# A change to a kernel

A Trainium2 kernel in Tile. Each change is traced through the code before it is run; then its result is given, and at the end why.

## The inputs

From the reference program:

~~~python
D_MODEL = 1024
BATCH = 1
SEQ = 1024
DEPTH = 2
CHUNK = 64
N_MIXERS = 2
N_RWKV = (DEPTH + 1) // 2
N_SSM = DEPTH // 2
RWKV_HEAD = 64
RWKV_HEADS = D_MODEL // RWKV_HEAD
DECAY_LORA = 64
AAA_LORA = 64
GATE_LORA = 160
GN_EPS = 64e-5
SSM_GROUP = 16
SSM_GROUPS = D_MODEL // SSM_GROUP
SSM_STATE = 64
D_FF = 4 * D_MODEL
DN_ALPHA = (2.0 * DEPTH) ** 0.25
DN_BETA = (8.0 * DEPTH) ** -0.25
LN_EPS = 1e-5
kernel_name = "rwkv7_s5_interleaved_deepnorm_trunk"
~~~

The reference program's inputs, by name, type and shape:

~~~text
x: float32 [1, 1024, 1024]
ln_g: float32 [4, 1024]
ln_b: float32 [4, 1024]
rw_mu: float32 [1, 6, 1024]
rw_w0: float32 [1, 1024]
rw_w1: float32 [1, 1024, 64]
rw_w2: float32 [1, 64, 1024]
rw_a0: float32 [1, 1024]
rw_a1: float32 [1, 1024, 64]
rw_a2: float32 [1, 64, 1024]
rw_g1: float32 [1, 1024, 160]
rw_g2: float32 [1, 160, 1024]
rw_k_k: float32 [1, 1024]
rw_k_a: float32 [1, 1024]
rw_r_k: float32 [1, 16, 64]
rw_wr: float32 [1, 1024, 1024]
rw_wk: float32 [1, 1024, 1024]
rw_wv: float32 [1, 1024, 1024]
rw_wo: float32 [1, 1024, 1024]
rw_lnx_g: float32 [1, 1024]
rw_lnx_b: float32 [1, 1024]
s5_a_re: float32 [1, 64, 64]
s5_a_im: float32 [1, 64, 64]
s5_log_dt: float32 [1, 64]
s5_b_re: float32 [1, 64, 64, 16]
s5_b_im: float32 [1, 64, 64, 16]
s5_c_re: float32 [1, 64, 16, 64]
s5_c_im: float32 [1, 64, 16, 64]
s5_d: float32 [1, 1024]
s5_w_glu: float32 [1, 1024, 2048]
mlp_w1: float32 [2, 1024, 4096]
mlp_w2: float32 [2, 4096, 1024]
~~~

## The kernel

This version passes the check below. Parts that the changes do not touch are left out, as marked.

~~~python
import math
from contextlib import ExitStack, contextmanager
import concourse.bass as bass
import concourse.tile as tile
from concourse import mybir
from concourse.masks import make_identity
F32 = mybir.dt.float32
F32R = mybir.dt.float32r
AF = mybir.ActivationFunctionType
ALU = mybir.AluOpType
AX = mybir.AxisListType
PSUM = bass.MemoryType.PSUM
DRAM = bass.MemoryType.DRAM
C = 1024
T = 1024
HT = 512
KT = 8
L = 64
KB2 = 2
INS1 = 12
INS2 = 13
VSH = (-1, 2, 2, 4, 64)
INS3 = 12
PACE = None
# ... lines 25 to 27 left out
LNG = (1, 3, 5)
LNT = (2, 5)
TB = 2
LN8R = 400000
MIXR = 100
W0B = 5
ARB = 5
GB = (2, 3, 4)
GV = True
AEN = (0, 0, 0, 0)
SEN = False
KBB = 2
KTB = 4
OB = 2
GTB = 1
LGB = 1
GWT = 'sq'
RK = (6000, 3000, 1000, 2500, 2000, 7000, 2600)
PB = 3
STB = 3
EB = (1, 1, 1, 1, (), 1)
GNG = (0, 0)
XM0 = False
G1L = True
WLG = (3, (), 0, 1)
STO = ()
STE = "scalar"
MIX0R = 1500
LNU = (6,)
VM = ((0, 1, 3), (1, 3))
DECAY = math.exp(-0.5)
ALPHA = math.sqrt(2.0)
GN_EPS = 64e-5
LN_EPS = 1e-5
PV = ["mu0", "mu1", "mu2", "mu3", "mu4", "mu5", "w0", "a0", "k_k", "k_a", "r_k",
      "g0", "g1", "g2", "g3", "b0", "b1", "b2", "b3", "d"]
def trunk(ctx, tc, A):
    nc = tc.nc
    V, S, G, PE, SP = nc.vector, nc.scalar, nc.gpsimd, nc.tensor, nc.sync
    cp = ctx.enter_context(tc.tile_pool(name="cp", bufs=1))
    dr = ctx.enter_context(tc.tile_pool(name="dr", bufs=1, space=DRAM))
    wp = ctx.enter_context(tc.tile_pool(name="wp", bufs=3))
    ap = ctx.enter_context(tc.tile_pool(name="ap", bufs=1))
    tp = ctx.enter_context(tc.tile_pool(name="tp", bufs=2))
    pd = ctx.enter_context(tc.tile_pool(name="pd", bufs=3, space=PSUM))
    pl = ctx.enter_context(tc.tile_pool(name="pl", bufs=1, space=PSUM))
    pa = ctx.enter_context(tc.tile_pool(name="pa", bufs=2, space=PSUM))
    pc = ctx.enter_context(tc.tile_pool(name="pc", bufs=2, space=PSUM))
    @contextmanager
    def rank(base):
        keep = tc.cur_priority
        tc.cur_priority = base
        yield
        tc.cur_priority = keep
    kctx = ctx.enter_context(ExitStack())
    kp = kctx.enter_context(tc.tile_pool(name="kp", bufs=1))
    ident = cp.tile([128, 128], F32, name="ident")
    make_identity(nc, ident)
    pv = cp.tile([128, len(PV), KT], F32, name="pv")
    SP.dma_start(pv, A["pv"])
    pvh = cp.tile([128, 2, KT], F32, name="pvh")
    V.tensor_scalar(pvh, pv[:, 6:8], 0.5, None, op0=ALU.mult)
    kam = cp.tile([128, KT], F32, name="kam")
    V.tensor_scalar(kam, pv[:, PV.index("k_a")], -1.0, 1.0, op0=ALU.mult, op1=ALU.add)
    half = cp.tile([128, 1], F32, name="half")
    V.memset(half, 0.5)
    mum = cp.tile([128, 6, KT], F32, name="mum")
    V.tensor_scalar(mum, pv[:, 0:6], -1.0, 1.0, op0=ALU.mult, op1=ALU.add)
    def vec(n, k):
        i = PV.index(n)
        return pv[:, i, k : k + 1]
    ones_c = cp.tile([128, 128], F32, name="ones_c")
    V.memset(ones_c, 1.0 / C)
    hsel = cp.tile([128, 2], F32, name="hsel")
# ... lines 102 to 104 left out
    rksel = cp.tile([128, KT, 2], F32, name="rksel")
# ... lines 106 to 109 left out
    cmask = kp.tile([128, 8, L], F32, name="cmask")
    V.memset(cmask, 1.0)
    V.memset(cmask[:, :, 0:1], 0.0)
    mhalf = cp.tile([128, 64], F32, name="mhalf")
    V.memset(mhalf, -0.5)
    esum = cp.tile([128, 8], F32, name="esum")
    V.tensor_reduce(esum, ident.rearrange("p (b u) -> p b u", u=16), axis=AX.X, op=ALU.add)
    emask = cp.tile([128, 2], F32, name="emask")
    V.tensor_reduce(emask, esum.rearrange("p (b e) -> p e b", e=2), axis=AX.X, op=ALU.add)
    amask = cp.tile([128, 1, 2, L], F32, name="amask")
    V.memset(amask, 1.0)
    for p0 in (0, 64):
        for j, base in ((0, -1), (1, 0)):
# ... lines 123 to 126 left out
            )
    def split(src, hi, lo, e=None):
        S.copy(hi, src)
        (e or V).tensor_sub(lo, src, hi.bitcast(F32))
    def turn(out, x, idt, upper):
        if upper:
            PE.matmul(out, x, idt, start=True, stop=True)
        else:
            PE.transpose(out, x, idt)
    nw = [0]
    low = {}
    def wload(src, kt, n, key=None):
        step = 512 // n
        out = []
        for k0 in range(0, kt, step):
            kept = low.get((key, k0)) if key else None
            raw = wp.tile([128, step, n], F32, tag="wraw", name="wraw", bufs=2)
            SP.dma_start(raw, src[:, k0 : k0 + step])
            hi = wp.tile([128, step, n], F32R, tag="whi", name="whi")
            lo = wp.tile([128, step, n], F32R, tag="wlo", name="wlo")
            nw[0] += 1
            if kept is not None:
                SP.dma_start(lo.bitcast(F32).rearrange("p k n -> p (k n)"), kept)
                S.copy(hi, raw)
            else:
                split(raw, hi, lo, G if nw[0] % WLG[0] in WLG[1] and WLG[2] <= nw[0] < WLG[3] else V)
                if key:
                    low[key, k0] = dr.tile([128, 512], F32, name=f"low{len(low)}")
                    SP.dma_start(low[key, k0], lo.bitcast(F32).rearrange("p k n -> p (k n)"))
            out += [(hi[:, k], lo[:, k]) for k in range(step)]
        return out
    bulk, hops = [], []
    ST = getattr(nc, STE)
    def mmb(p, w, x, **kw):
        bulk.append((PE.matmul(p, w, x, **kw).ins, x.shape[-1]))
    def mm3(p, whi, wlo, xh, xl, first, last):
        mmb(p, whi, xh, start=first, stop=False)
        mmb(p, whi, xl, start=False, stop=False)
        mmb(p, wlo, xh, start=False, stop=last)
    def pace(first, pauses, step):
        at, lim = 0, []
# ... lines 168 to 173 left out
        for ins, n in bulk:
            while j + 1 < len(lim) and lim[j + 1][0] <= done:
                j += 1
            if j >= 0 and done < at:
                tc.add_manual_dep(ins, lim[j][1], mybir.DependencyInfo(
                    mybir.DependencyClass.NoSync, mybir.DependencyReason.DATA), reason="pace")
            done += n
    def dense(p, w, xs):
        n = len(xs)
        for k in range(n):
            mm3(p, w[k][0], w[k][1], xs[k][0], xs[k][1], k == 0, k == n - 1)
    def optile(H, hl):
        if H == 1:
            return sp.tile([128, HT], F32R, tag="oB" + hl, name="oB" + hl, bufs=8)
        return ap.tile([128, HT], F32R, tag="oA" + hl, name="oA" + hl, bufs=8)
    def operand(src, H=0, e=None):
        h, l = optile(H, "h"), optile(H, "l")
        split(src, h, l, e)
        return h, l
    def psd():
        return pd.tile([128, HT], F32, tag="d", name="d")
    names = ["r", "k", "sg", "a", "g", "y"]
    scr = {n: dr.tile([C, T], F32, name="s_" + n) for n in names}
    scr["v"] = dr.tile([T, C], F32, name="s_v")
    carry_p = cp.tile([128, 3], F32, name="carry_p")
    pick = cp.tile([128, 2, 128], F32, name="pick")
    for j in range(2):
        V.tensor_copy(pick[:, j].rearrange("p (q n) -> p q n", q=4),
                      ident[:, 64 * j : 64 * j + 32].unsqueeze(1).broadcast_to([128, 4, 32]))
    def rwkv_proj(H):
        t0 = H * HT
        xs = []
        def wraw(nm, k0):
            w = wp.tile([128, 4, 128], F32, tag="wraw", name="wsc", bufs=2)
            SP.dma_start(w, A[nm][:, k0 : k0 + 4])
            return w
        first = []
        for k in range(KT):
            t = ap.tile([128, HT + 1], F32, tag="xs", name="xs", bufs=8)
# ... lines 213 to 220 left out
        def spare(tag, n, bufs, pool=kp):
            t = pool.tile([128, n, HT], F32R, tag=tag, name="oS", bufs=bufs)
            return [t[:, k] for k in range(n)]
        def spare0():
            t = spare("vsa", 2, 2) + spare("vsa", 2, 2)
            for _ in range(4):
                t += spare("kbt", 1, KTB)
            t += [stash[:, k, l] for k in (1, 2, 3) for l in range(2)]
            t += spare("o", 1, OB) + spare("o", 1, OB)
            return [(t[2 * k], t[2 * k + 1]) for k in range(KT)]
        def mixes(j, dst=None):
            for k in range(KT):
                m = tp.tile([128, HT], F32, tag="m", name="m")
# ... lines 234 to 236 left out
                else:
                    m2 = tp.tile([128, HT], F32, tag="ev", name="m2", bufs=3)
# ... lines 239 to 257 left out
        def scaled(nm, parts):
            p = psd()
            n = 128 // len(parts)
            for k0 in range(0, KT, 4):
                w = first.pop(0) if first else wraw(nm, k0)
                for q, m in enumerate(parts):
                    wq = w[:, :, q * n : q * n + n]
                    G.tensor_mul(wq, wq, m[:, k0 : k0 + 4].unsqueeze(2).broadcast_to([128, 4, n]))
                hi = wp.tile([128, 4, 128], F32R, tag="whi", name="whi")
                lo = wp.tile([128, 4, 128], F32R, tag="wlo", name="wlo")
                split(w, hi, lo)
                for k in range(4):
                    mm3(p, hi[:, k], lo[:, k], xo[k0 + k][0], xo[k0 + k][1], k0 + k == 0, k0 + k == KT - 1)
            return p
        def shifted(nm, ci, js):
            p1 = scaled(nm, [mum[:, j] for j in js])
            p2 = scaled(nm, [pv[:, j] for j in js])
            e = tp.tile([128, HT], F32, tag="ev", name="e2", bufs=3)
            S.copy(e, p2)
            hd = tp.tile([128, HT], F32, tag="ev", name="hd", bufs=3)
# ... lines 278 to 284 left out
        def half_sigmoid(t):
            S.activation(t, t, AF.Identity, bias=half, scale=0.5)
        hd = shifted("wa1", 0, (1, 4))
        S.activation(hd[0:64], hd[0:64], AF.Tanh)
        if H == 0:
            stash = ap.tile([128, 2 * KB2, 2, HT], F32R, tag="q", name="stash", bufs=1)
# ... lines 291 to 295 left out
        def gate_c():
            p = scaled("g1c", [mum[:, 5], pv[:, 5]])
            e = tp.tile([128, HT], F32, tag="ev", name="e2", bufs=3)
            S.copy(e, p)
            p = psd()
            PE.matmul(p, pick[:, 0], e, start=True, stop=False, skip_group_check=True)
            PE.matmul(p[:, 1:], pick[:, 1], e[:, 0 : HT - 1], start=False, stop=H == 0, skip_group_check=True)
            if H == 0:
                V.tensor_copy(carry_p[:, 2:3], e[:, HT - 1 :])
            else:
                PE.matmul(p[:, 0:1], pick[:, 1], carry_p[:, 2:3], start=False, stop=True, skip_group_check=True)
            hd = tp.tile([128, HT], F32, tag="ev", name="hd", bufs=3)
# ... lines 308 to 312 left out
        def gate_a():
            hd = shifted("g1a", 1, (5,))
            S.activation(hd, hd, AF.Tanh, scale=0.5)
            half_sigmoid(hd)
            split(hd, *gx)
        for f in ((gate_a, gate_c) if G1L else (gate_c, gate_a)):
            f()
        def store_out(out, n, e):
            (ST if out in STO else SP).dma_start(scr[out][n * 128 : (n + 1) * 128, t0 : t0 + HT], e)
        w2, wg = [None], [None, None]
        def rates(n):
# ... lines 324 to 330 left out
            for j, out in ((0, "sg"), (1, "a")):
                e = tp.tile([128, HT], F32, tag="ev", name="ev", bufs=3)
# ... lines 333 to 335 left out
        def gate(n):
            if n % 4 == 0:
                wg[0] = wload(A["g2a"][:, n // 4], 4, 128, f"g2a{n}")
                rawb = wp.tile([128, 512], F32, tag="wraw", name="w2raw", bufs=2)
                SP.dma_start(rawb, A["g2b"][:, n * 128 : n * 128 + 512])
                wg[1] = wp.tile([128, 512], F32R, tag="whi", name="w2st")
# ... lines 342 to 347 left out
            e = tp.tile([128, HT], F32, tag="ev", name="ev", bufs=3)
            S.copy(e, p)
            store_out("g", n, e)
        def square(wn, out, xm, n):
            p = psd()
            dense(p, wload(A[wn][n], KT, 128, f"{wn}{n}"), xm)
            e = tp.tile([128, HT], F32, tag="ev", name="ev", bufs=3)
            S.copy(e, p)
            store_out(out, n, e)
# ... lines 357 to 386 left out
        for cb in range(4):
# ... lines 388 to 400 left out
            for h in range(2):
                e = tp.tile([128, 2, 256], F32, tag="ev", name="evv", bufs=3)
# ... lines 403 to 409 left out
    NC, NP = 4, 4
# ... lines 411 to 415 left out
    def elem(m):
        D = Unit()
        D.m, D.H, D.q, D.t0 = m, m // 4, m % 2, (m // 2) * 256
        D.KB, D.AR, D.o, D.vsa = [], [], {}, {}
        D.bo = kp.tile([128, NC, NP], F32, tag="bo", name="bo", bufs=3)
        D.PL = kp.tile([128, NC, NP], F32, tag="PL", name="PL", bufs=3)
        for j in range(2):
            n0 = 4 * D.q + 2 * j
            ld = {}
            for nm in ("k", "sg", "a", "r"):
                t = kp.tile([128, 512], F32, tag="ld" + nm, name="ld" + nm, bufs=EB[3] if nm in EB[4] else 1)
# ... lines 427 to 430 left out
            def v3(t):
                return t.rearrange("p (c l) -> p c l", l=L)
            def per(i):
                return slice(256 * i, 256 * i + 256)
            def ci(t):
                return t[:, :, 2 * j : 2 * j + 2].rearrange("p c i -> p i c")
            sq = kp.tile([128, HT], F32, tag="sq", name="sq", bufs=EB[0])
            kk = kp.tile([128, HT], F32, tag="kk", name="kk", bufs=EB[1])
# ... lines 439 to 441 left out
            ps = pa.tile([128, HT], F32, tag="a", name="pss")
            for tt in range(4):
                PE.matmul(ps[:, tt * 2 : tt * 2 + 2], sq[:, tt * 128 : (tt + 1) * 128], hsel, start=True, stop=True)
            rn = kp.tile([128, 8], F32, tag="rn", name="rn", bufs=2)
# ... lines 446 to 449 left out
            pn = pa.tile([128, HT], F32, tag="a", name="pn")
# ... lines 451 to 454 left out
            E = kp.tile([128, 8, L + 1], F32, tag="E", name="E", bufs=EB[5])
# ... lines 456 to 459 left out
            kf = kp.tile([128, HT], F32, tag="kf", name="kf", bufs=EB[2])
# ... lines 461 to 464 left out
            ar = kp.tile([128, 8, 2, L], F32, tag="AR", name="AR", bufs=ARB)
            kb = kp.tile([128, 8, 2, L], F32, tag="KB", name="KB", bufs=KBB)
# ... lines 467 to 474 left out
            pb = pa.tile([128, HT], F32, tag="a", name="pb")
# ... lines 476 to 484 left out
    def amat(D):
        shp = [128, 2, NC, NP, 2, L]
        if D.m in (1, 3, 5):
            at = ap.tile(shp, F32, tag="q", name="AT2", bufs=1)
        else:
            at = kp.tile(shp, F32, tag="AT", name="AT", bufs=1)
        D.at = at
        for j in range(2):
            for c2 in range(2):
                pp = [pa.tile([128, 2, 2, 128], F32, tag="a", name="pA") for h in range(2)]
# ... lines 495 to 504 left out
    def kbtrans(D):
        D.kbt = {}
        for j in range(2):
            for c2 in range(2):
                p = pc.tile([128, 2, 2, 128], F32, tag="c", name="pT")
                for cc in range(2):
                    for i in range(2):
                        PE.transpose(p[:, cc, i], D.KB[j][:, 4 * i + 2 * c2 + cc].rearrange("p j l -> p (j l)"), ident)
                t = kp.tile([128, 2, 2, 128], F32, tag="kbt", name="kbt", bufs=KTB)
                S.copy(t, p)
                D.kbt[j, c2] = t
    def invert(D):
        at = D.at
        xa = kp.tile([128, 32, 32], F32, tag="xa", name="xa", bufs=1)
        x1 = kp.tile([128, 2, 16, 32], F32, tag="x1", name="x1", bufs=1)
        tmp = x1[:, 0].rearrange("p u j -> p (u j)")
        blk = x1[:, 1]
        xh = pl.tile([128, HT], F32, tag="l", name="xh")
        xv = xh.rearrange("p (t j) -> p t j", t=32)
        xt = kp.tile([128, 16, L], F32, tag="XT", name="XT", bufs=2)
# ... lines 525 to 545 left out
        pv1 = pl2 = pl.tile([128, HT], F32, tag="l", name="pv1").rearrange("p (u j) -> p u j", u=16)
# ... lines 547 to 568 left out
    def pct(name):
        return pc.tile([128, HT], F32, tag="c", name=name)[:, 0:256].rearrange("p (i v) -> p i v", i=NP)
    def chain(D, half):
        q, AR, at, xt = D.q, D.AR, D.at, D.xt
        if half == 0:
            hops.append([])
        vsa = kp.tile([128, 2, 2, NP, 64], F32, tag="vsa", name="vsa", bufs=2)
# ... lines 576 to 581 left out
        if st is None:
            st = kp.tile([128, NP, 64], F32, tag="st", name="st", bufs=STB)
            V.memset(st, 0.0)
        o = kp.tile([128, 2, NP, 64], F32, tag="o", name="o", bufs=OB)
        for cl in range(2):
            c = 2 * half + cl
            hop = []
            def arc(i, k):
                return AR[i // 2][:, 4 * (i % 2) + c, k]
# ... lines 591 to 595 left out
            R = o[:, cl]
# ... lines 597 to 606 left out
            stn = kp.tile([128, NP, 64], F32, tag="st", name="st", bufs=STB)
# ... lines 608 to 620 left out
    def gnorm(D, half):
        def gwt(shape, name):
            if D.m < 4:
                return tp.tile(shape, F32, tag="la", name=name, bufs=2)
            return kp.tile(shape, F32, tag=GWT, name=name, bufs=1)
        q, o, vsa = D.q, D.o[half], D.vsa[half]
        t0 = D.t0 + half * 128
        og = o.rearrange("p c i v -> p (c i) v")
        bc = [128, 8, 64]
        sm = kp.tile([128, 8], F32, tag="sm", name="sm", bufs=2)
        V.tensor_reduce(sm, og, axis=AX.X, op=ALU.add)
        V.tensor_scalar(sm, sm, 1.0 / 64, None, op0=ALU.mult)
        (G if GNG[0] else V).tensor_sub(og, og, sm.unsqueeze(2).broadcast_to(bc))
        sq = gwt([128, 8, 64], "osq")
        S.activation(sq, og, AF.Square)
        vr = kp.tile([128, 8], F32, tag="sm", name="vr", bufs=2)
        V.tensor_reduce(vr, sq, axis=AX.X, op=ALU.add)
        V.tensor_scalar(vr, vr, 1.0 / 64, GN_EPS, op0=ALU.mult, op1=ALU.add)
        G.tensor_tensor(vr, vr, mhalf[:, 0:8], op=ALU.pow)
        (G if GNG[1] else V).tensor_mul(og, og, vr.unsqueeze(2).broadcast_to(bc))
        vt = gwt([128, 2, NP, 64], "vt")
        if half == 0:
            D.lg = kp.tile([128, 2, 256], F32, tag="lg", name="lg", bufs=LGB)
            for h in range(2):
                for j in range(2):
                    fs = slice(q * 512 + h * 256, q * 512 + h * 256 + 256)
                    SP.dma_start(D.lg[64 * (1 - h) : 64 * (1 - h) + 64, j], A["lnx"][j : j + 1, fs].broadcast_to([64, 256]))
        lg = D.lg
        for h in range(2):
            hs = slice(64 * (1 - h), 64 * (1 - h) + 64)
            G.tensor_mul(vt[hs], vsa[hs, :, h],
                         D.bo[hs, 2 * half : 2 * half + 2].unsqueeze(3).broadcast_to([64, 2, NP, 64]))
        o2 = o.rearrange("p c i v -> p c (i v)")
        v2 = vt.rearrange("p c i v -> p c (i v)")
        G.tensor_add(v2, v2, lg[:, 1:2].broadcast_to([128, 2, 256]))
        G.tensor_mul(o2, o2, lg[:, 0:1].broadcast_to([128, 2, 256]))
        G.tensor_add(o, o, vt)
        rows = slice(q * 512, q * 512 + 512)
        gt = kp.tile([128, NP, 128], F32, tag="gt", name="gt", bufs=GTB)
        SP.dma_start(gt, scr["g"][rows, t0 : t0 + 128].rearrange("(i p) t -> p i t", p=128))
        p = pc.tile([128, HT], F32, tag="c", name="py").rearrange("p (u h c l) -> p u h c l", u=2, h=2, c=2)
        for u in range(2):
            for c in range(2):
                PE.transpose(p[:, u, :, c], o[:, c, 2 * u : 2 * u + 2].rearrange("p i v -> p (i v)"), ident)
        V.tensor_mul(gt, gt, p.rearrange("p u h c l -> p (u h) (c l)"))
        SP.dma_start(scr["y"][rows, t0 : t0 + 128].rearrange("(i p) t -> p i t", p=128), gt)
    def run(gen):
        for _ in gen:
            pass
# ... lines 670 to 721 left out
    def htile(H):
        if H == 0:
            return ap.tile([128, HT + 1], F32, tag="xs", name="hA", bufs=8)[:, 0:HT]
        return sp.tile([128, HT], F32, tag="hB", name="hB", bufs=8)
    def layer_norm(h, gi, H, split_out=True):
        g, b = f"g{gi}", f"b{gi}"
        def lt(name, tag="la"):
            return tp.tile([128, HT], F32, tag=tag, name=name, bufs=2)
        def plt(name):
            return pl.tile([128, HT], F32, tag="l", name=name)
        a, b2 = lt("sa"), lt("sb")
        G.tensor_add(a, h[0], h[1])
        G.tensor_add(a, a, h[2])
        V.tensor_add(b2, h[3], h[4])
        for t in h[5:7]:
            V.tensor_add(b2, b2, t)
        V.tensor_add(a, a, b2)
        pm = plt("pm")
        PE.matmul(pm, ones_c, a, start=True, stop=False)
        PE.matmul(pm, ones_c, h[7], start=False, stop=True)
        for t in h:
            V.tensor_sub(t, t, pm)
        sa = [lt("sq0"), lt("sq1")]
        for k, t in enumerate(h):
            if k < 2:
                S.activation(sa[k], t, AF.Square)
            else:
                q = lt("sq", "m")
                S.activation(q, t, AF.Square)
                (G if k % 2 else V).tensor_add(sa[k % 2], sa[k % 2], q)
        pq = plt("pq")
        for t in range(4):
            for j in range(2):
                PE.matmul(pq[:, t : t + 1], sa[j][:, t * 128 : (t + 1) * 128], ones_c[:, 0:1], start=j == 0, stop=j == 1)
        rs = tp.tile([128, 4], F32, tag="rs", name="rs")
        V.tensor_scalar(rs, pq[:, 0:4], LN_EPS, None, op0=ALU.add)
        G.tensor_tensor(rs, rs, mhalf[:, 0:4], op=ALU.pow)
        rb = lt("rb").rearrange("p (t n) -> p t n", t=4)
        S.copy(rb, rs.unsqueeze(2).broadcast_to([128, 4, 128]))
        pr = plt("pr")
        for t in range(4):
            PE.transpose(pr[:, t * 128 : (t + 1) * 128], rb[:, t], ident)
        ops = []
        for k, t in enumerate(h):
            V.tensor_mul(t, t, pr)
            S.activation(t, t, AF.Identity, bias=vec(b, k), scale=vec(g, k))
            if split_out:
                ops.append(operand(t, H, G if k in LNG else V))
        return ops
    def last_norm(h, gi, c):
        g, b = f"g{gi}", f"b{gi}"
        HW = HT // 2
        cs = slice(HW * c, HW * c + HW)
        hc = [t[:, cs] for t in h]
        ab = tp.tile([128, 2, HW], F32, tag="la", name="sab", bufs=2)
# ... lines 777 to 781 left out
        pm = pl.tile([128, HT], F32, tag="l", name="pm")[:, 0:HW]
# ... lines 783 to 785 left out
        sab = tp.tile([128, 2, HW], F32, tag="la", name="sq01", bufs=2)
        for k, t in enumerate(hc):
# ... lines 788 to 790 left out
            else:
                q = tp.tile([128, HT], F32, tag="m", name="sq")[:, 0:HW]
                S.activation(q, t, AF.Square)
                (G if k in LNT else V).tensor_add(sab[:, int(k in LNT)], sab[:, int(k in LNT)], q)
        pq = pl.tile([128, HT], F32, tag="l", name="pq")
# ... lines 796 to 798 left out
        rs = tp.tile([128, 4], F32, tag="rs", name="rs")[:, 0:2]
        V.tensor_scalar(rs, pq[:, 0:2], LN_EPS, None, op0=ALU.add)
        G.tensor_tensor(rs, rs, mhalf[:, 0:2], op=ALU.pow)
        rb = tp.tile([128, 4, 128], F32, tag="la", name="rb", bufs=2)
        S.copy(rb[:, 0:2], rs.unsqueeze(2).broadcast_to([128, 2, 128]))
        pr = pl.tile([128, HT], F32, tag="l", name="pr")
# ... lines 805 to 813 left out
    def yload(H):
        ys = []
        for k in range(KT):
            y = tp.tile([128, HT], F32, tag="m", name="yl")
            SP.dma_start(y, scr["y"][k * 128 : (k + 1) * 128, H * HT : (H + 1) * HT])
            ys.append(operand(y, H))
        return ys
    def wo(H):
        t0 = H * HT
        ys = yload(H)
        hs = []
        for n in range(KT):
            p = psd()
            dense(p, wload(A["wo"][n], KT, 128), ys)
            h = htile(H)
            SP.dma_start(h, A["xT"][n * 128 : (n + 1) * 128, t0 : t0 + HT])
            V.scalar_tensor_tensor(h, h, ALPHA, p, op0=ALU.mult, op1=ALU.add)
            hs.append(h)
        return hs
    def mlp(i, H, h, xo):
        nb = 32 // KB2
        nw = 512 // KB2
        qs = {}
        def up(b):
            qs[b] = []
            for n in range(KB2):
                p = psd()
                dense(p, wload(A["mw1"][i, b * KB2 + n], KT, 128), xo)
                r = tp.tile([128, HT], F32, tag="ev", name="rl", bufs=3)
                S.activation(r, p, AF.Relu)
                G.tensor_mul(r, r, r)
                qt = qbuf[:, n + KB2 * (b % 2)]
                split(r, qt[:, 0], qt[:, 1])
                qs[b].append((qt[:, 0], qt[:, 1]))
        def down(b, cs=slice(0, HT)):
            for n2 in range(C // nw):
                w = wload(A["mw2"][i, b, n2], KB2, nw)
                for n in range(nw // 128):
                    p = psd()[:, cs]
                    dense(p, [(x[:, n * 128 : (n + 1) * 128], y[:, n * 128 : (n + 1) * 128]) for x, y in w],
                          [(x[:, cs], y[:, cs]) for x, y in qs[b]])
                    z = h[n2 * (nw // 128) + n][:, cs]
                    if b == 0:
                        V.scalar_tensor_tensor(z, z, ALPHA, p, op0=ALU.mult, op1=ALU.add)
                    else:
                        V.tensor_add(z, z, p)
        up(0)
        last = TB if i == 1 and H == 1 else 0
        for b in range(nb - last):
            if b + 1 < nb:
                up(b + 1)
            down(b)
            yield
        if last:
            for b in range(nb - last + 1, nb):
                up(b)
            for c in range(2):
                for b in range(nb - last, nb):
                    down(b, slice(256 * c, 256 * c + 256))
                yield
    def glu(H, h):
        ys = yload(H)
        for n in range(KT):
            p1, p2 = psd(), psd()
            dense(p2, wload(A["glu"][KT + n], KT, 128), ys)
            s = tp.tile([128, HT], F32, tag="ev", name="sgl", bufs=3)
            S.activation(s, p2, AF.Tanh, scale=0.5)
            G.tensor_scalar(s, s, 0.5, 0.5, op0=ALU.mult, op1=ALU.add)
            dense(p1, wload(A["glu"][n], KT, 128), ys)
            V.tensor_mul(s, s, p1)
            V.scalar_tensor_tensor(h[n], h[n], ALPHA, s, op0=ALU.mult, op1=ALU.add)
    SL = 8
    NSC = HT // SL
    tT = dr.tile([KT, 128, 2, 512], F32, name="tT")
    tB = dr.tile([KT, 128, 4, 2, 128], F32, name="tB")
    tC = dr.tile([KT, 128, 4, 2, 128], F32, name="tC")
    def s5_tables():
        n = [0]
        def t32():
            n[0] += 1
            return pp.tile([128, 32], F32, name=f"q{n[0]}")
        pw = pp.tile([128, 9, 2, 32], F32, name="pw")
# ... lines 896 to 904 left out
        MG = 12582912.0
# ... lines 906 to 912 left out
        V.tensor_scalar(th, th, 0.5, None, op0=ALU.mult)
# ... lines 914 to 916 left out
        V.tensor_scalar(cs, cs, math.pi, None, op0=ALU.min)
# ... lines 918 to 920 left out
        V.tensor_scalar(tq, tq, 2.0, None, op0=ALU.mult)
# ... lines 922 to 962 left out
        kpad = pp.tile([128, 16, 16, 4], F32, name="kpad")
        G.memset(kpad, 0.0)
        for f in range(KT):
            gs = slice(4 * f, 4 * f + 4)
            bc = pp.tile([128, 2, 2, 4, 16], F32, tag="bc", name="bc", bufs=1)
            SP.dma_start(bc, A["s5bc"][f])
            bb = pp.tile([128, 2, 4, 16], F32, tag="bb", name="bb", bufs=1)
            tw = pp.tile([128, 4, 9, 16], F32, tag="tw", name="tw", bufs=1)
# ... lines 971 to 979 left out
            ca = pp.tile([128, 4, 2, 9, 16], F32, tag="ca", name="ca", bufs=1)
            bp = pp.tile([128, 4, 2, 8, 16], F32, tag="bp", name="bp", bufs=1)
            def expand(out, src, npow, neg):
                sh4 = [128, 4, npow, 16]
                pr_ = pw[:, 0:npow, 0, gs].rearrange("p j g -> p g j").unsqueeze(3).broadcast_to(sh4)
                pi_ = pw[:, 0:npow, 1, gs].rearrange("p j g -> p g j").unsqueeze(3).broadcast_to(sh4)
                sr = src[0].unsqueeze(2).broadcast_to(sh4)
                si = src[1].unsqueeze(2).broadcast_to(sh4)
                w = tw[:, :, 0:npow]
                G.tensor_mul(out[0], pr_, sr)
                V.tensor_mul(w, pi_, si)
                V.tensor_sub(out[0], out[0], w)
                G.tensor_mul(out[1], pr_, si)
                V.tensor_mul(w, pi_, sr)
                V.tensor_add(out[1], out[1], w)
                if neg:
                    V.tensor_scalar(out[1], out[1], -1.0, None, op0=ALU.mult)
            expand((ca[:, :, 0], ca[:, :, 1]), (bc[:, 1, 0], bc[:, 1, 1]), 9, True)
            expand((bp[:, :, 0], bp[:, :, 1]), (bb[:, 0], bb[:, 1]), 8, False)
            SP.dma_start(tC[f], ca[:, :, :, 1:9].rearrange("p g r t c -> p g r (t c)"))
            p = pa.tile([128, 4, 128], F32, tag="a", name="pk")
            for g2 in range(4):
# ... lines 1002 to 1006 left out
            for par in range(2):
                ps_ = slice(64 * par, 64 * par + 16)
                S.copy(kpad[ps_, 8:].rearrange("p t c g -> p g (t c)"), p[ps_])
            tv = tT[f].rearrange("(s c) two n -> two c s n", c=16)
            for par in range(2):
                src = kpad[64 * par : 64 * par + 16, 1:9].rearrange("p t c g -> p (t c g)")
                SP.dma_start(tv[par], bass.AP(src.tensor, src.offset, [src.ap[0], (64, SL), src.ap[1]]))
            bs = pp.tile([128, 4, 2, 128], F32, tag="bs", name="bs", bufs=1)
            for hf in range(2):
                p = pa.tile([128, 2, 2, 128], F32, tag="a", name="pb2")
# ... lines 1017 to 1022 left out
    def s5(H, h):
        hb = s5p.tile([128, 32, 2, NSC + 1], F32, tag="hb", name="hb", bufs=1)
        if H == 0:
            V.memset(hb[:, :, :, 0:1], 0.0)
        else:
            V.tensor_copy(hb[:, :, :, 0], carry[0])
        ug = []
        for f2 in range(4):
            u1 = s5p.tile([128, 8, SL, 16], F32, tag="u1", name="u1", bufs=2)
            for s2 in range(2):
                p = pa.tile([128, 4, 128], F32, tag="a", name="pu1")
                for j in range(2):
                    src = h[2 * f2 + j].rearrange("p (c s) -> p c s", s=SL)
                    for s in range(4):
                        turn(p[64 * j : 64 * j + 64, s], src[:, :, SL - 1 - 4 * s2 - s], ident, j)
                S.copy(u1[:, :, 4 * s2 : 4 * s2 + 4].rearrange("p g s c -> p s g c"),
                       p.rearrange("p s (g c) -> p s g c", g=8))
            for j in range(2):
                f = 2 * f2 + j
                ps_ = slice(64 * j, 64 * j + 64)
                p = pc.tile([128, HT], F32, tag="c", name="pu2").rearrange("p (g n) -> p g n", g=8)
                for g in range(8):
                    PE.transpose(p[:, g], u1[ps_, g].rearrange("p s c -> p (s c)"), ident[ps_, ps_])
                u = s5p.tile([128, 8, NSC], F32, tag="ug", name="ug", bufs=8)
                S.copy(u, p)
                ug.append(u)
                tb = s5p.tile([128, 4, 2, 128], F32, tag="tab", name="tb", bufs=4)
                SP.dma_start(tb, tB[f])
                p = pa.tile([128, 4, 2, NSC], F32, tag="a", name="pbu")
                for g2 in range(4):
                    for ri in range(2):
                        for par in range(2):
                            qs = slice(64 * par, 64 * par + 64)
                            PE.matmul(p[qs, g2, ri], tb[:, g2, ri, qs], u[:, 2 * g2 + par], start=True, stop=True)
                S.copy(hb[:, 4 * f : 4 * f + 4, :, 1:], p)
        def advance(dst, src, l):
            n = len(range(*dst.indices(NSC + 1)))
            for e, g0, g1 in ((V, 0, 16), (G, 16, 32)) if n > 16 else ((V, 0, 32),):
                shp = [128, g1 - g0, 2, n]
                t1, t2 = (s5p.tile([128, 1024], F32, tag="u1", name=nm, bufs=2)[:, 0 : (g1 - g0) * 2 * n].rearrange(
                    "p (g r n) -> p g r n", g=g1 - g0, r=2) for nm in ("t1", "t2"))
                x = hb[:, g0:g1, :, src]
                e.tensor_mul(t1, x, aw[:, l, g0:g1].unsqueeze(3).broadcast_to(shp))
                for ri in range(2):
                    e.tensor_mul(t2[:, :, ri], x[:, :, 1 - ri],
                                 bw[:, l, g0:g1, ri : ri + 1].broadcast_to([128, g1 - g0, n]))
                e.tensor_add(t1, t1, t2)
                y = hb[:, g0:g1, :, dst]
                e.tensor_add(y, y, t1)
# ... lines 1072 to 1079 left out
        if H == 0:
            carry[0] = sp.tile([128, 32, 2], F32, tag="cy", name="cy", bufs=1)
            V.tensor_copy(carry[0], hb[:, :, :, NSC])
        for f2 in range(4):
            y1 = s5p.tile([128, SL, 4, 2, 16], F32, tag="u1", name="y1", bufs=2)
            tabs = []
            for f in (2 * f2, 2 * f2 + 1):
                tt = s5p.tile([128, 2, 512], F32, tag="tab", name="tt", bufs=4)
                SP.dma_start(tt, tT[f])
                tcm = s5p.tile([128, 4, 2, 128], F32, tag="tab", name="tcm", bufs=4)
                SP.dma_start(tcm, tC[f])
                tabs.append((f, tt.rearrange("p two (n g) -> p two g n", g=4), tcm))
            for par in range(2):
                qs = slice(64 * par, 64 * par + 64)
                p = pc.tile([128, HT], F32, tag="c", name="py").rearrange("p (g n) -> p g n", g=4)
                for g2 in range(4):
                    for j, (f, tv, tcm) in enumerate(tabs):
                        PE.matmul(p[64 * j : 64 * j + 64, g2], ug[f][:, 2 * g2 + par], tv[:, par, g2],
                                  start=g2 == 0, stop=False, skip_group_check=True)
                for g2 in range(4):
                    for ri in range(2):
                        for j, (f, tv, tcm) in enumerate(tabs):
                            PE.matmul(p[64 * j : 64 * j + 64, g2], hb[qs, 4 * f + g2, ri, 0:NSC], tcm[qs, g2, ri],
                                      start=False, stop=ri == 1, skip_group_check=True)
                S.copy(y1[:, :, :, par].rearrange("p t g c -> p g t c"), p.rearrange("p g (t c) -> p g t c", t=SL))
            for j in range(2):
                f = 2 * f2 + j
                js = slice(64 * j, 64 * j + 64)
                p = pa.tile([128, SL, NSC], F32, tag="a", name="pyt")
                for t in range(SL):
                    PE.transpose(p[:, t], y1[js, t].rearrange("p g r c -> p (g r c)"), ident[js, js])
                y = s5p.tile([128, HT], F32, tag="yg", name="yg", bufs=1)
                V.scalar_tensor_tensor(y.rearrange("p (c t) -> p t c", t=SL), h[f].rearrange("p (c t) -> p t c", t=SL),
                                       vec("d", f), p, op0=ALU.mult, op1=ALU.add)
                S.activation(y, y, AF.Gelu_apprx_tanh)
                SP.dma_start(scr["y"][f * 128 : (f + 1) * 128, H * HT : (H + 1) * HT], y)
    def store(H, h):
        for k in range(KT):
            SP.dma_start(A["out"][k * 128 : (k + 1) * 128, H * HT : (H + 1) * HT], h[k])
    core()
    kctx.close()
    sp = ctx.enter_context(tc.tile_pool(name="sp", bufs=1))
    aw = sp.tile([128, 4, 32, 2], F32, name="aw")
    bw = sp.tile([128, 4, 32, 2], F32, name="bw")
    qbuf = ap.tile([128, 2 * KB2, 2, HT], F32R, tag="q", name="qbuf", bufs=1)
    tc.cur_priority = 200000
    hA, xo = first_out
# ... lines 1127 to 1129 left out
    hB = wo(1)
# ... lines 1131 to 1133 left out
    with tc.tile_pool(name="pp", bufs=1) as pp:
        with rank(S5R):
            s5_tables()
    s5p = ctx.enter_context(tc.tile_pool(name="s5p", bufs=1))
    with rank(99000):
        layer_norm(hA, 1, 0, False)
    with rank(99300):
        s5(0, hA)
    mb = mlp(0, 1, hB, xoB)
    for _ in range(INS3):
# ... lines 1144 to 1148 left out
    with rank(99000):
        layer_norm(hB, 1, 1, False)
    with rank(99400):
        s5(1, hB)
    ma = mlp(1, 0, hA, xo)
    for _ in range(INS2):
# ... lines 1155 to 1181 left out
    def blocks(w, n, kt=KT):
        return w.reshape(kt, 128, w.shape[1] // n, n).transpose(2, 1, 0, 3)
    for nm in ("wr", "wk"):
        out[nm] = blocks(g["rw_" + nm][0], 128)
    def gperm(w):
        return w.reshape(-1, 2, 2, 2, 2, 64)[:, :, :, :, ::-1].transpose(0, 1, 2, 4, 3, 5).reshape(-1, C)
    out["wo"] = blocks(gperm(g["rw_wo"][0].T).T, 128)
    def hperm(w):
        return w.reshape(-1, 2, 4, 2, 64).transpose(0, 1, 3, 2, 4).reshape(-1, C)
# ... lines 1191 to 1204 left out
    def states(a):
        return a.reshape((32, 2, 64) + a.shape[2:]).transpose((1, 2, 0) + tuple(range(3, a.ndim + 1))).reshape((128, 32) + a.shape[2:])
# ... lines 1207 to 1209 left out
    bc = np.stack([np.stack([states(g["s5_b_re"][0]), states(g["s5_b_im"][0])]),
                   np.stack([states(g["s5_c_re"][0].transpose(0, 2, 1)), states(g["s5_c_im"][0].transpose(0, 2, 1))])])
    out["s5bc"] = bc.reshape(2, 2, 128, KT, 4, 16).transpose(3, 2, 0, 1, 4, 5)
    return {n: np.ascontiguousarray(a) for n, a in out.items()}
def kernel(**inputs):
# ... lines 1215 to 1219 left out
    aps = {n[3:-5]: nc.dram_tensor(n, a.shape, mybir.dt.from_np(a.dtype), kind="ExternalInput").ap()
           for n, a in arrays.items()}
    aps["out"] = nc.dram_tensor("out_0_dram", (C, T), F32, kind="ExternalOutput").ap()
# ... lines 1223 to 1227 left out
~~~

## The check

Each version is built for the chip and then run in the instruction-level simulator with its race detector on. The run must end, and the outputs must be finite and agree with the reference within bounds. A version can fail by a data race, a semaphore race, a deadlock, NaN or inf, wrong values, a read of memory that it has not written, or a refusal by the build. The simulator fills memory that was never written with NaN and refuses most reads of bytes that still belong to an earlier tile. Tile gives a tile its slot at its first write; tiles of one tag take their slots in the order in which the code first writes them, while other ready work may be reordered; a deadlock over slots is found when the kernel is built. The race detector takes semaphore waits and drains, with what follows from them, as order. Queue order serves between TensorE's matmuls and transposes, except in the row-tile case below; on another engine it does not order a compute instruction's write after an earlier compute instruction's read, whatever the distance. It also counts as data races, when nothing orders them, two engines on one PSUM bank and 32-partition quadrant, reads included; two matmuls from different row tiles of one tiling mode into one bank and quadrant; and two Pool instructions in which different Q7 cores both read or both write the same 16 partitions, the cores being counted from each operand's start partition. A wait on an engine's compute instruction covers its earlier compute instructions. Most reads of SBUF or PSUM bytes last written under another tensor's name are refused, padding included.

## Change 1, to the kernel above

~~~diff
--- before.py
+++ after.py
@@ -28,6 +28,8 @@
 LNG = (1, 3, 5)
 LNT = (2, 5)
 TB = 2
+TBF = 4
+UF = 4
 LN8R = 400000
 MIXR = 100
 W0B = 5
@@ -196,10 +198,6 @@
     scr = {n: dr.tile([C, T], F32, name="s_" + n) for n in names}
     scr["v"] = dr.tile([T, C], F32, name="s_v")
     carry_p = cp.tile([128, 3], F32, name="carry_p")
-    pick = cp.tile([128, 2, 128], F32, name="pick")
-    for j in range(2):
-        V.tensor_copy(pick[:, j].rearrange("p (q n) -> p q n", q=4),
-                      ident[:, 64 * j : 64 * j + 32].unsqueeze(1).broadcast_to([128, 4, 32]))
     def rwkv_proj(H):
         t0 = H * HT
         xs = []
@@ -209,7 +207,7 @@
             return w
         first = []
         for k in range(KT):
-            t = ap.tile([128, HT + 1], F32, tag="xs", name="xs", bufs=8)
+            t = ap.tile([128, HT + 1], F32, tag="xs", name="xs", bufs=9)
             if H == 0:
                 V.memset(t[:, 0:1], 0.0)
                 SP.dma_start(t[:, 1:], A["xT"][k * 128 : (k + 1) * 128, 0:HT])
@@ -297,6 +295,10 @@
             p = scaled("g1c", [mum[:, 5], pv[:, 5]])
             e = tp.tile([128, HT], F32, tag="ev", name="e2", bufs=3)
             S.copy(e, p)
+            pick = wp.tile([128, 2, 128], F32, tag="wraw", name="pick", bufs=2)
+            for j in range(2):
+                V.tensor_copy(pick[:, j].rearrange("p (q n) -> p q n", q=4),
+                              ident[:, 64 * j : 64 * j + 32].unsqueeze(1).broadcast_to([128, 4, 32]))
             p = psd()
             PE.matmul(p, pick[:, 0], e, start=True, stop=False, skip_group_check=True)
             PE.matmul(p[:, 1:], pick[:, 1], e[:, 0 : HT - 1], start=False, stop=H == 0, skip_group_check=True)
@@ -721,9 +723,9 @@
             gnorm(last, 1)
     def htile(H):
         if H == 0:
-            return ap.tile([128, HT + 1], F32, tag="xs", name="hA", bufs=8)[:, 0:HT]
-        return sp.tile([128, HT], F32, tag="hB", name="hB", bufs=8)
-    def layer_norm(h, gi, H, split_out=True):
+            return ap.tile([128, HT + 1], F32, tag="xs", name="hA", bufs=9)[:, 0:HT]
+        return sp.tile([128, HT], F32, tag="hB", name="hB", bufs=9)
+    def layer_norm(h, gi, H, split_out=True, steps=False):
         g, b = f"g{gi}", f"b{gi}"
         def lt(name, tag="la"):
             return tp.tile([128, HT], F32, tag=tag, name=name, bufs=2)
@@ -764,6 +766,12 @@
         ops = []
         for k, t in enumerate(h):
             V.tensor_mul(t, t, pr)
+            if steps:
+                h[k] = htile(H)
+                S.activation(h[k].rearrange("p (s c) -> p s c", s=SL), t.rearrange("p (c s) -> p s c", s=SL),
+                             AF.Identity, bias=vec(b, k), scale=vec(g, k))
+                SP.dma_start(tH[H, k], h[k])
+                continue
             S.activation(t, t, AF.Identity, bias=vec(b, k), scale=vec(g, k))
             if split_out:
                 ops.append(operand(t, H, G if k in LNG else V))
@@ -872,7 +880,13 @@
                     down(b, slice(256 * c, 256 * c + 256))
                 yield
     def glu(H, h):
-        ys = yload(H)
+        ys = []
+        for k in range(KT):
+            y = tp.tile([128, HT], F32, tag="m", name="yl")
+            SP.dma_start(y, tY[H, k])
+            V.scalar_tensor_tensor(y, h[k], vec("d", k), y, op0=ALU.mult, op1=ALU.add)
+            S.activation(y, y, AF.Gelu_apprx_tanh)
+            ys.append(operand(y, H))
         for n in range(KT):
             p1, p2 = psd(), psd()
             dense(p2, wload(A["glu"][KT + n], KT, 128), ys)
@@ -881,10 +895,15 @@
             G.tensor_scalar(s, s, 0.5, 0.5, op0=ALU.mult, op1=ALU.add)
             dense(p1, wload(A["glu"][n], KT, 128), ys)
             V.tensor_mul(s, s, p1)
-            V.scalar_tensor_tensor(h[n], h[n], ALPHA, s, op0=ALU.mult, op1=ALU.add)
+            z = htile(H)
+            V.scalar_tensor_tensor(z.rearrange("p (c s) -> p s c", s=SL), h[n].rearrange("p (s c) -> p s c", s=SL), ALPHA,
+                                   s.rearrange("p (s c) -> p s c", s=SL), op0=ALU.mult, op1=ALU.add)
+            h[n] = z
     SL = 8
     NSC = HT // SL
-    tT = dr.tile([KT, 128, 2, 512], F32, name="tT")
+    tT = dr.tile([128, 2, KT, 4, 128], F32, name="tT")
+    tH = dr.tile([2, KT, 128, HT], F32, name="tH")
+    tY = dr.tile([2, KT, 128, HT], F32, name="tY")
     tB = dr.tile([KT, 128, 4, 2, 128], F32, name="tB")
     tC = dr.tile([KT, 128, 4, 2, 128], F32, name="tC")
     def s5_tables():
@@ -960,7 +979,10 @@
         V.tensor_mul(tq, nr, li)
         V.tensor_sub(ci, ci, tq)
         V.tensor_mul(ci, ci, den)
-        kpad = pp.tile([128, 16, 16, 4], F32, name="kpad")
+        pwr = pp.tile([128, 8, 2, 32], F32, name="pwr")
+        for j in range(8):
+            S.copy(pwr[:, j], pw[:, 7 - j])
+        kpad = pp.tile([128, TBF, 4, 16, 16], F32, name="kpad")
         G.memset(kpad, 0.0)
         for f in range(KT):
             gs = slice(4 * f, 4 * f + 4)
@@ -979,7 +1001,7 @@
             V.tensor_add(bb[:, 1], bb[:, 1], w3)
             ca = pp.tile([128, 4, 2, 9, 16], F32, tag="ca", name="ca", bufs=1)
             bp = pp.tile([128, 4, 2, 8, 16], F32, tag="bp", name="bp", bufs=1)
-            def expand(out, src, npow, neg):
+            def expand(out, src, pw, npow, neg):
                 sh4 = [128, 4, npow, 16]
                 pr_ = pw[:, 0:npow, 0, gs].rearrange("p j g -> p g j").unsqueeze(3).broadcast_to(sh4)
                 pi_ = pw[:, 0:npow, 1, gs].rearrange("p j g -> p g j").unsqueeze(3).broadcast_to(sh4)
@@ -994,8 +1016,8 @@
                 V.tensor_add(out[1], out[1], w)
                 if neg:
                     V.tensor_scalar(out[1], out[1], -1.0, None, op0=ALU.mult)
-            expand((ca[:, :, 0], ca[:, :, 1]), (bc[:, 1, 0], bc[:, 1, 1]), 9, True)
-            expand((bp[:, :, 0], bp[:, :, 1]), (bb[:, 0], bb[:, 1]), 8, False)
+            expand((ca[:, :, 0], ca[:, :, 1]), (bc[:, 1, 0], bc[:, 1, 1]), pw, 9, True)
+            expand((bp[:, :, 0], bp[:, :, 1]), (bb[:, 0], bb[:, 1]), pwr, 8, False)
             SP.dma_start(tC[f], ca[:, :, :, 1:9].rearrange("p g r t c -> p g r (t c)"))
             p = pa.tile([128, 4, 128], F32, tag="a", name="pk")
             for g2 in range(4):
@@ -1006,11 +1028,13 @@
                                   ca[ps_, g2, ri, 0:8].rearrange("p t c -> p (t c)"), start=ri == 0, stop=ri == 1)
             for par in range(2):
                 ps_ = slice(64 * par, 64 * par + 16)
-                S.copy(kpad[ps_, 8:].rearrange("p t c g -> p g (t c)"), p[ps_])
-            tv = tT[f].rearrange("(s c) two n -> two c s n", c=16)
-            for par in range(2):
-                src = kpad[64 * par : 64 * par + 16, 1:9].rearrange("p t c g -> p (t c g)")
-                SP.dma_start(tv[par], bass.AP(src.tensor, src.offset, [src.ap[0], (64, SL), src.ap[1]]))
+                S.copy(kpad[ps_, f % TBF, :, 8:].rearrange("p g t c -> p g (t c)"), p[ps_])
+            if f % TBF == TBF - 1:
+                for par in range(2):
+                    for s in range(SL):
+                        SP.dma_start(
+                            tT[16 * s : 16 * s + 16, par, f - TBF + 1 : f + 1].rearrange("c f g n -> c (f g) n"),
+                            kpad[64 * par : 64 * par + 16, :, :, 8 - s : 16 - s].rearrange("c f g t e -> c (f g) (t e)"))
             bs = pp.tile([128, 4, 2, 128], F32, tag="bs", name="bs", bufs=1)
             for hf in range(2):
                 p = pa.tile([128, 2, 2, 128], F32, tag="a", name="pb2")
@@ -1027,34 +1051,22 @@
         else:
             V.tensor_copy(hb[:, :, :, 0], carry[0])
         ug = []
-        for f2 in range(4):
-            u1 = s5p.tile([128, 8, SL, 16], F32, tag="u1", name="u1", bufs=2)
-            for s2 in range(2):
-                p = pa.tile([128, 4, 128], F32, tag="a", name="pu1")
-                for j in range(2):
-                    src = h[2 * f2 + j].rearrange("p (c s) -> p c s", s=SL)
-                    for s in range(4):
-                        turn(p[64 * j : 64 * j + 64, s], src[:, :, SL - 1 - 4 * s2 - s], ident, j)
-                S.copy(u1[:, :, 4 * s2 : 4 * s2 + 4].rearrange("p g s c -> p s g c"),
-                       p.rearrange("p s (g c) -> p s g c", g=8))
-            for j in range(2):
-                f = 2 * f2 + j
-                ps_ = slice(64 * j, 64 * j + 64)
-                p = pc.tile([128, HT], F32, tag="c", name="pu2").rearrange("p (g n) -> p g n", g=8)
-                for g in range(8):
-                    PE.transpose(p[:, g], u1[ps_, g].rearrange("p s c -> p (s c)"), ident[ps_, ps_])
-                u = s5p.tile([128, 8, NSC], F32, tag="ug", name="ug", bufs=8)
-                S.copy(u, p)
-                ug.append(u)
-                tb = s5p.tile([128, 4, 2, 128], F32, tag="tab", name="tb", bufs=4)
-                SP.dma_start(tb, tB[f])
-                p = pa.tile([128, 4, 2, NSC], F32, tag="a", name="pbu")
-                for g2 in range(4):
-                    for ri in range(2):
-                        for par in range(2):
-                            qs = slice(64 * par, 64 * par + 64)
-                            PE.matmul(p[qs, g2, ri], tb[:, g2, ri, qs], u[:, 2 * g2 + par], start=True, stop=True)
-                S.copy(hb[:, 4 * f : 4 * f + 4, :, 1:], p)
+        for f in range(KT):
+            if f % UF == 0:
+                u = s5p.tile([128, 8 * UF, NSC], F32, tag="ug", name="ug", bufs=KT // UF)
+                for s in range(SL):
+                    SP.dma_start(u[16 * s : 16 * s + 16],
+                                 tH[H, f : f + UF, :, NSC * s : NSC * s + NSC].rearrange("f (g c) n -> c (f g) n", g=8))
+            ug.append(u[:, 8 * (f % UF) : 8 * (f % UF) + 8])
+            tb = s5p.tile([128, 4, 2, 128], F32, tag="tab", name="tb", bufs=4)
+            SP.dma_start(tb, tB[f])
+            p = pa.tile([128, 4, 2, NSC], F32, tag="a", name="pbu")
+            for g2 in range(4):
+                for ri in range(2):
+                    for par in range(2):
+                        qs = slice(64 * par, 64 * par + 64)
+                        PE.matmul(p[qs, g2, ri], tb[:, g2, ri, qs], ug[f][:, 2 * g2 + par], start=True, stop=True)
+            S.copy(hb[:, 4 * f : 4 * f + 4, :, 1:], p)
         def advance(dst, src, l):
             n = len(range(*dst.indices(NSC + 1)))
             for e, g0, g1 in ((V, 0, 16), (G, 16, 32)) if n > 16 else ((V, 0, 32),):
@@ -1080,39 +1092,27 @@
         if H == 0:
             carry[0] = sp.tile([128, 32, 2], F32, tag="cy", name="cy", bufs=1)
             V.tensor_copy(carry[0], hb[:, :, :, NSC])
-        for f2 in range(4):
-            y1 = s5p.tile([128, SL, 4, 2, 16], F32, tag="u1", name="y1", bufs=2)
-            tabs = []
-            for f in (2 * f2, 2 * f2 + 1):
-                tt = s5p.tile([128, 2, 512], F32, tag="tab", name="tt", bufs=4)
-                SP.dma_start(tt, tT[f])
-                tcm = s5p.tile([128, 4, 2, 128], F32, tag="tab", name="tcm", bufs=4)
-                SP.dma_start(tcm, tC[f])
-                tabs.append((f, tt.rearrange("p two (n g) -> p two g n", g=4), tcm))
-            for par in range(2):
-                qs = slice(64 * par, 64 * par + 64)
-                p = pc.tile([128, HT], F32, tag="c", name="py").rearrange("p (g n) -> p g n", g=4)
-                for g2 in range(4):
-                    for j, (f, tv, tcm) in enumerate(tabs):
-                        PE.matmul(p[64 * j : 64 * j + 64, g2], ug[f][:, 2 * g2 + par], tv[:, par, g2],
-                                  start=g2 == 0, stop=False, skip_group_check=True)
-                for g2 in range(4):
-                    for ri in range(2):
-                        for j, (f, tv, tcm) in enumerate(tabs):
-                            PE.matmul(p[64 * j : 64 * j + 64, g2], hb[qs, 4 * f + g2, ri, 0:NSC], tcm[qs, g2, ri],
-                                      start=False, stop=ri == 1, skip_group_check=True)
-                S.copy(y1[:, :, :, par].rearrange("p t g c -> p g t c"), p.rearrange("p g (t c) -> p g t c", t=SL))
-            for j in range(2):
-                f = 2 * f2 + j
-                js = slice(64 * j, 64 * j + 64)
-                p = pa.tile([128, SL, NSC], F32, tag="a", name="pyt")
-                for t in range(SL):
-                    PE.transpose(p[:, t], y1[js, t].rearrange("p g r c -> p (g r c)"), ident[js, js])
-                y = s5p.tile([128, HT], F32, tag="yg", name="yg", bufs=1)
-                V.scalar_tensor_tensor(y.rearrange("p (c t) -> p t c", t=SL), h[f].rearrange("p (c t) -> p t c", t=SL),
-                                       vec("d", f), p, op0=ALU.mult, op1=ALU.add)
-                S.activation(y, y, AF.Gelu_apprx_tanh)
-                SP.dma_start(scr["y"][f * 128 : (f + 1) * 128, H * HT : (H + 1) * HT], y)
+        for f in range(KT):
+            tt = s5p.tile([128, 2, 4, 128], F32, tag="tab", name="tt", bufs=4)
+            SP.dma_start(tt, tT[:, :, f])
+            tcm = s5p.tile([128, 4, 2, 128], F32, tag="tab", name="tcm", bufs=4)
+            SP.dma_start(tcm, tC[f])
+            ring, tag = ((pc, "c"), (pa, "a"))[f % 2]
+            p = ring.tile([128, HT], F32, tag=tag, name="py").rearrange("p (g n) -> p g n", g=8)
+            for g in range(8):
+                PE.matmul(p[:, g], tt[:, g % 2, g // 2], ug[f][:, g], start=g == 0, stop=False, skip_group_check=True)
+            for g in range(8):
+                qs = slice(64 * (g % 2), 64 * (g % 2) + 64)
+                for ri in range(2):
+                    PE.matmul(p[:, g], tcm[qs, g // 2, ri], hb[qs, 4 * f + g // 2, ri, 0:NSC],
+                              start=False, stop=ri == 1, skip_group_check=True)
+            if f % 2 == 0:
+                y = s5p.tile([128, 16, NSC], F32, tag="u1", name="yg", bufs=2)
+            S.copy(y[:, 8 * (f % 2) : 8 * (f % 2) + 8], p)
+            if f % 2:
+                for s in range(SL):
+                    SP.dma_start(tY[H, f - 1 : f + 1, :, NSC * s : NSC * s + NSC].rearrange("f (g c) n -> c (f g) n", g=8),
+                                 y[16 * s : 16 * s + 16])
     def store(H, h):
         for k in range(KT):
             SP.dma_start(A["out"][k * 128 : (k + 1) * 128, H * HT : (H + 1) * HT], h[k])
@@ -1136,7 +1136,7 @@
             s5_tables()
     s5p = ctx.enter_context(tc.tile_pool(name="s5p", bufs=1))
     with rank(99000):
-        layer_norm(hA, 1, 0, False)
+        layer_norm(hA, 1, 0, False, True)
     with rank(99300):
         s5(0, hA)
     mb = mlp(0, 1, hB, xoB)
@@ -1147,7 +1147,7 @@
         xo = layer_norm(hA, 2, 0)
     run(mb)
     with rank(99000):
-        layer_norm(hB, 1, 1, False)
+        layer_norm(hB, 1, 1, False, True)
     with rank(99400):
         s5(1, hB)
     ma = mlp(1, 0, hA, xo)
~~~

### Trace

1. The diff, hunk by hunk.
- Constants: `TBF = 4`, `UF = 4`.
- `pick` leaves `cp`; it is rebuilt inside `gate_c` as a tile of tag "wraw" (`wp`, bufs=2).
- Tags "xs" and "hB" go from 8 to 9 slots.
- `layer_norm(steps=True)`: the final activation writes a new `htile`, permuted (c s) to (s c), and stores it to `tH[H, k]`.
- `glu`: loads `tY[H, k]`, adds `d*h`, applies Gelu, and writes its result into a new `htile`, permuted back.
- DRAM: `tT` becomes [128, 2, KT, 4, 128]; `tH`, `tY` are new.
- `s5_tables`: new `pwr`; `kpad` becomes [128, 4, 4, 16, 16]; `expand` takes the power table; `tT` is stored four f at a time.
- `s5` input: transposes ("pu1", "pu2", `u1`) are replaced by DMAs from `tH` into tag "ug" (2 slots).
- `s5` output: one PSUM tile `p` per f, alternating `pc`/`pa`; operands swapped; `y` (tag "u1") is stored to `tY`.
- Both `layer_norm(..., 1, ...)` calls pass `steps=True`.

2. `pick`. Size 2*128*4 = 1024 bytes, under the 2048 of "wraw". `scaled("g1c", ...)` has already issued the splits of its two `wraw` tiles, so a slot frees without needing `pick`. The two `V.tensor_copy` write `pick[:, 0]` and `pick[:, 1]` fully before the matmuls read them, on each call. Whether prefetched tiles in `first` still hold slots depends on lines 213 to 220, left out; `first.pop(0)` in the first `scaled` calls consumes them from `shifted("wa1", ...)` on. Nothing printed blocks here.

3. Nine slots of "xs"/"hB". In `layer_norm`, 8 old tiles are live. k=0: new `h[0]` takes slot nine; the activation is the last reader of old `t`, which then frees. k=1 takes that slot; k=7 takes the slot of old `h[6]`. The list is changed at index k after `enumerate` has yielded it, so `t` stays the old tile. In `glu`, all `h[k]` are read in the first loop, then `z` for n=0 takes the free slot, and `V.scalar_tensor_tensor(z..., h[n]...)` releases old `h[n]`. Each write needs one free slot, and the preceding trip supplies it.

4. Space. "xs" grows 513*4 = 2052 bytes before padding, "hB" 2048, `cp` shrinks 1024. `kpad` grows from 16*16*4*4 = 4096 to 4*4*16*16*4 = 16384 bytes, `pwr` adds 8*2*32*4 = 2048. In `s5p`, "ug" is 2*(32*64*4) = 16384, equal to the old 8*2048; "yg" (2048) goes. The total cannot be formed with tiles left out, so a refusal for space stays possible but is not shown.

5. `tH` and "ug". New `h[k]` holds time c*8+s at column s*64+c. The load `tH[H, f:f+4, :, 64s:64s+64]` as "c (f g) n" puts channel 16g+c of tile f at partition 16s+c, index (f g). f stride is 128*512 elements, g stride 16*512, 8*16*512 = 128*512, so (f g) merges. The eight values of s cover partitions 0 to 127. f=0 and f=4 each allocate; two tiles, two slots; the H=1 call waits for the H=0 readers, which do not depend on it. All `tH[H, k]` are written by `layer_norm` before.

6. Reversal of s. The old `u` held step `SL - 1 - 4*s2 - s` at partition block s; the new one holds step s. The weight for step s is power 7-s: `S.copy(pwr[:, j], pw[:, 7 - j])` gives it to `bp`. For `tT`: old block s read `kpad` from t = 1+s, for step 7-s; with s' = 7-s that is start 8-s', matching `8 - s : 16 - s`. s=0 reads 8:16, s=7 reads 1:9, both inside 16. `G.memset(kpad, 0.0)` covers t<8. Stores at f=3 and f=7 fill `tT[:, par, 0:4]` and `[4:8]`. Which `bb`/`bp` slice feeds "pk" is partly in lines 1004 to 1005, left out.

7. Output values. First loop: `PE.matmul(p[:, g], tt[:, g % 2, g // 2], ug[f][:, g], start=g == 0, ...)` yields [128 (t c), 64 n] for group g = 2*g2+par. g=0 clears the bits of the bank on all four quadrants; g=1..7 write disjoint columns 64g to 64g+63 and overwrite. The Trainium skill, "PSUM — Partial Sum Buffer", gives this idiom as valid for disjoint columns. The second loop accumulates on set bits. The arithmetic holds.

8. Row tiles in the second loop. Which partitions do the operands start at?
`qs = slice(64 * (g % 2), 64 * (g % 2) + 64)`
`PE.matmul(p[:, g], tcm[qs, g // 2, ri], hb[qs, 4 * f + g // 2, ri, 0:NSC], start=False, ...)`
- g=0: rows 0 to 63, output columns 0 to 63, partitions 0 to 127.
- g=1: rows 64 to 127, output columns 64 to 127, partitions 0 to 127.
- g=4: rows 0 to 63 again; g=7: rows 64 to 127, columns 448 to 511.
The Trainium skill, "TensorE: Matmul & The Clock Gate", takes the row tile position from the start partition of the operands, so even and odd g are two row tiles of one mode (K=64, M=128). `p` is [128, 512] fp32, 2048 bytes, one bank, and every matmul writes all four quadrants.

9. Is there a wait between (g=0, ri=1) and (g=1, ri=0)? They are adjacent on TensorE. Inputs `tcm` and `hb` are complete before g=0, and no instruction of another engine lies between them that could carry an order. Tile gives two TensorE instructions queue order only, which does not serve across row tiles. The Trainium skill, "PSUM — Partial Sum Buffer", states that different row tiles cannot access one bank at once and that software must synchronise them; disjoint columns do not help. In the old code `p = pc.tile(...)` stood inside `for par in range(2)`, so each row tile had its own tile and bank; that separation went with the removed block. `skip_group_check=True` adds no order. The check counts this pair as a data race, first at `s5(0, hA)`, f=0, and seven times per f.

10. The "pbu" matmuls contract over 128 partitions and differ only in `p[qs]`, the column tile: one row tile, separate quadrants.

11. `y` and `tY`. `S.copy` fills halves 0:8 (f even) and 8:16 (f odd) before the eight stores; `p` partition 16t+c maps to column block t of `tY`, the (s c) order of `h[k]` in `glu`. `y` is 4096 bytes in "u1", following `t1`/`t2`, whose readers finish in `advance`. f=1,3,5,7 fill all of `tY[H]`. `S.copy` is the only reader of `p`. In `glu`, `z` permutes back to (c s), all inputs in SBUF from partition 0.

12. Weighing. A build refusal for space (step 4, up to about 17 KiB more while `pp` is open) would come first but is only possible. The row-tile conflict of steps 8 and 9 follows from printed lines on every schedule, before any output is compared. Slots, layouts and written bytes close in steps 2, 3, 5, 6, 7 and 11. The forecast is a data race on the PSUM bank of "py".

Verdict before the run: it fails with a data race (chance of passing: 6 in 100).

### Result

The version failed with a data race.

~~~text
PsumBankConflict: PSUM bank conflict (core 0): PE WRITE(py_13779) and the earlier PE WRITE(py_13779) both use PSUM bank 7, partitions 0-31, and nothing orders them: the earlier instruction is PE instruction #7207 and engine PE is only synchronized with PE instructions through #7191. PSUM collision: two Tensor Engine matmuls from different row tiles (stationary operands at SBUF partitions 0 and 64, tiling mode 64x128) write the same PSUM bank quadrant (partitions 0-127 and 0-127) without ordering. The PE array runs different row tiles of one tiling mode concurrently; on trn2 this is NRT error 1004 (PSUM_COLLISION) at 4 or more fp32 columns per matmul and silently wrong sums at 1-2 columns.
Prior Instruction I-13789 :  PE Matmult out=[dt.float32@py_13779_set:[[512, 128], [1, 64]]] in=[dt.float32@hb_13481_set+65:[[4160, 64], [1, 64]], dt.float32@tcm_13777_set+128:[[1024, 64], [1, 128]]] start_tensor_calc=False stop_tensor_calc=True tile_size=(64, 128) tile_position=(0, 0) 
Current Instruction I-13790 :  PE Matmult out=[dt.float32@py_13779_set+64:[[512, 128], [1, 64]]] in=[dt.float32@hb_13481_set+266240:[[4160, 64], [1, 64]], dt.float32@tcm_13777_set+65536:[[1024, 64], [1, 128]]] start_tensor_calc=False stop_tensor_calc=False tile_size=(64, 128) tile_position=(64, 0) 
~~~

## Trying a fix

Steps 8 and 9 already found it. Bank 7 holds py_13779; I-13789 is g=0, ri=1 on row tile (0, 0), I-13790 is g=1, ri=0 on row tile (64, 0), both PE. PE instruction #7207 is unsynchronized: waits reach only #7191. Each parity needs its own bank.

~~~diff
--- before.py
+++ after.py
@@ -1098,16 +1098,18 @@
             tcm = s5p.tile([128, 4, 2, 128], F32, tag="tab", name="tcm", bufs=4)
             SP.dma_start(tcm, tC[f])
-            ring, tag = ((pc, "c"), (pa, "a"))[f % 2]
-            p = ring.tile([128, HT], F32, tag=tag, name="py").rearrange("p (g n) -> p g n", g=8)
-            for g in range(8):
-                PE.matmul(p[:, g], tt[:, g % 2, g // 2], ug[f][:, g], start=g == 0, stop=False, skip_group_check=True)
-            for g in range(8):
-                qs = slice(64 * (g % 2), 64 * (g % 2) + 64)
-                for ri in range(2):
-                    PE.matmul(p[:, g], tcm[qs, g // 2, ri], hb[qs, 4 * f + g // 2, ri, 0:NSC],
-                              start=False, stop=ri == 1, skip_group_check=True)
             if f % 2 == 0:
                 y = s5p.tile([128, 16, NSC], F32, tag="u1", name="yg", bufs=2)
-            S.copy(y[:, 8 * (f % 2) : 8 * (f % 2) + 8], p)
+            yv = y.rearrange("p (g r) n -> p r g n", r=2)
+            for par, (ring, tag) in enumerate(((pc, "c"), (pa, "a"))):
+                qs = slice(64 * par, 64 * par + 64)
+                p = ring.tile([128, HT], F32, tag=tag, name="py").rearrange("p (g n) -> p g n", g=8)
+                for g2 in range(4):
+                    PE.matmul(p[:, g2], tt[:, par, g2], ug[f][:, 2 * g2 + par],
+                              start=g2 == 0, stop=False, skip_group_check=True)
+                for g2 in range(4):
+                    for ri in range(2):
+                        PE.matmul(p[:, g2], tcm[qs, g2, ri], hb[qs, 4 * f + g2, ri, 0:NSC],
+                                  start=False, stop=ri == 1, skip_group_check=True)
+                S.copy(yv[:, par, 4 * (f % 2) : 4 * (f % 2) + 4], p[:, 0:4])
             if f % 2:
                 for s in range(SL):
~~~

Each bank now receives 64-row matmuls of one row tile only, and its next tile waits for the copy out of it. No pool grows: each f takes one slot of "c" and one of "a". Both copies together fill every group of `y`, and only the four written groups of `p` are read. The remaining risk is a wrong value hidden until now, such as a left-out "pk" line that depends on the order of `bp`. Chance of passing: 86 in 100.

The patched version passed the check.

The run confirms the cure in the simulator; the patched version was not run on a chip. One tile per parity adds no wait between the row tiles. It gives up the single full-bank tile and single copy per f: each "py" tile uses 256 of 512 columns. "Each parity needs its own bank" is too strong: a wait would also serve. The forecast's worry over the left-out "pk" line did not come true. No other printed place shows the slip.

## Why change 1 failed

The deciding rule stands in the check's text, and the PSUM page that step 9 names agrees: different row tiles of one tiling mode may not access one bank and quadrant at once, and software must order them. Before the change, `p = pc.tile(...)` inside `for par in range(2)` gave each row tile its own tile. A chip would be harmed too (not run): the matmuls write 64 columns, and error 1004 is reported from 4 up.

The trace in hindsight. Steps 8 and 9 decided it and hold. Step 6 puts the old step `SL - 1 - 4*s2 - s` at partition block s, where the old code's `u1[:, :, 4 * s2 : 4 * s2 + 4]` makes it block 4*s2 + s; its conclusion stands. The space doubt of steps 4 and 12 is settled, since the build succeeded. The patched version keeps `pick`, the nine slots, `pwr` and the `tT`, `tH`, `tY` layouts, so its pass supports steps 2, 3, 5 and 6, and step 11 as to the `tY` layout and `glu`, in the simulator only. It rewrote the first loop of step 7 and the copies into `y` of step 11, so it does not test those as they stood. Steps 2 and 6 rested partly on left-out lines (the prefetch into `first`, the operand feeding "pk"), and step 4 on a total that could not be formed.

To carry over. When a change merges matmul outputs into one PSUM tile, list the start partition and the row count of each matmul's operands: matmuls from different row tiles of one tiling mode (here 64 rows, from partitions 0 and 64) that write the same bank and quadrant need separate PSUM tiles, a wait or an explicit drain, even at disjoint columns.
